# A change to a kernel

A Trainium2 kernel in Tile. Each change is traced through the code before it is run; then its result is given, and at the end why.

## The inputs

From the reference program:

~~~python
D_MODEL = 1024
BATCH = 1
SEQ = 1024
DEPTH = 1
MIX_WIDTH = D_MODEL
POOL_WIDTH = MIX_WIDTH // 2
POOL_WINDOWS = (2, 4, 8, 16)
N_POOL_GROUPS = len(POOL_WINDOWS)
POOL_GROUP = POOL_WIDTH // N_POOL_GROUPS
NA_WIDTH = MIX_WIDTH - POOL_WIDTH
NA_HEAD_DIM = 64
NA_HEADS = NA_WIDTH // NA_HEAD_DIM
GRID_W = 64
WIN_ROWS = 8
WIN_COLS = 16
COL_BLOCK = 16
COL_BAND = 2 * WIN_COLS
N_COL_BLOCKS = GRID_W // COL_BLOCK
D_FF = 4 * D_MODEL
IN_WIDTH = POOL_WIDTH + 3 * NA_WIDTH
EPS = 1e-6
kernel_name = "hybrid_pool_neighbourhood_attn_block"
_drawn_inputs = setup_inputs
def setup_inputs(seed: int = 0) -> dict:
    key = jax.random.key(seed)
    ks = jax.random.split(key, 12)
    f32 = jnp.float32
    x = jax.random.normal(ks[0], (BATCH, SEQ, D_MODEL), f32)
    norm_mix_g = 1.0 + 0.02 * jax.random.normal(ks[1], (DEPTH, D_MODEL), f32)
    w_in = jax.random.normal(ks[2], (DEPTH, D_MODEL, IN_WIDTH), f32) * D_MODEL ** -0.5
    w_pool = jax.random.normal(ks[3], (DEPTH, N_POOL_GROUPS, POOL_GROUP, POOL_GROUP), f32) * POOL_GROUP ** -0.5
    pool_scale = 1.0 + 0.1 * jax.random.normal(ks[4], (DEPTH, POOL_WIDTH), f32)
    rpb = 0.5 * jax.random.normal(ks[5], (DEPTH, NA_HEADS, 2 * WIN_ROWS - 1, 2 * WIN_COLS - 1), f32)
    w_out = jax.random.normal(ks[6], (DEPTH, MIX_WIDTH, D_MODEL), f32) * MIX_WIDTH ** -0.5
    norm_mlp_g = 1.0 + 0.02 * jax.random.normal(ks[7], (DEPTH, D_MODEL), f32)
    w_up = jax.random.normal(ks[8], (DEPTH, D_MODEL, D_FF), f32) * D_MODEL ** -0.5
    w_down = jax.random.normal(ks[9], (DEPTH, D_FF, D_MODEL), f32) * D_FF ** -0.5
    final_g = 1.0 + 0.02 * jax.random.normal(ks[10], (D_MODEL,), f32)
    return {"x": x, "norm_mix_g": norm_mix_g, "w_in": w_in, "w_pool": w_pool,
            "pool_scale": pool_scale, "rpb": rpb, "w_out": w_out,
            "norm_mlp_g": norm_mlp_g, "w_up": w_up, "w_down": w_down,
            "final_g": final_g}
def setup_inputs(seed=0):
    import zlib
    import numpy as np
    out = dict(_drawn_inputs(seed))
    spreads = {}
    factors = {'norm_mix_g': 4.407, 'norm_mlp_g': 3.445, 'final_g': 2.916}
    for name, (base, spread) in spreads.items():
        noise = np.random.default_rng([zlib.crc32(name.encode()), seed]).standard_normal(out[name].shape)
        drawn = base * np.exp(spread * noise) if base else spread * noise
        out[name] = __import__('jax').numpy.asarray(drawn.astype(out[name].dtype))
    for name, factor in factors.items():
        out[name] = (out[name] * factor).astype(out[name].dtype)
    return out
~~~

## The kernel

This version passes the check below. Parts that the changes do not touch are left out, as marked.

~~~python
from contextlib import ExitStack
import concourse.bass as bass
import concourse.tile as tile
from concourse import mybir
from concourse.masks import make_identity
from concourse._compat import with_exitstack
F32 = mybir.dt.float32
F32R = mybir.dt.float32r
AF = mybir.ActivationFunctionType
ALU = mybir.AluOpType
PSUM = bass.MemoryType.PSUM
DRAM = bass.MemoryType.DRAM
P = 128
T = 1024
D = 1024
DFF = 4096
NC8 = 8
HALF = 512
WINDOWS = (2, 4, 8, 16)
GW = 64
EPS = 1e-6
BIG = 1e30
BANDS = ((0, 24, 0), (8, 32, 1), (24, 32, 1), (40, 24, 2))
WIDTHS = (24, 32, 24)
WOFF = (0, 24, 56)
# ... lines 26 to 32 stand in the diff
    nc = tc.nc
    x = x[0]
    w_in = w_in[0]
    w_pool = w_pool[0]
    rpb = rpb[0]
    w_out = w_out[0]
    w_up = w_up[0]
    w_down = w_down[0]
    out = out[0]
    const = ctx.enter_context(tc.tile_pool(name="const", bufs=1))
# ... lines 43 to 62 stand in the diff
    make_identity(nc, ident)
    mhalf = const.tile([P, 1], F32, name="mhalf")
    nc.gpsimd.memset(mhalf, -0.5)
    psc = const.tile([P, 4], F32, name="psc")
    ef = const.tile([P, 4, 16], F32, name="ef")
    for g, w in enumerate(WINDOWS):
# ... lines 69 to 72 left out
    def split(hi, lo, src, lo_eng=None):
        nc.scalar.copy(out=hi, in_=src)
        (lo_eng or nc.vector).tensor_tensor(out=lo, in0=src, in1=r32(hi), op=ALU.subtract)
    def rstd(ssq):
        ms = small.tile([P, 1], F32, tag="ms", name="ms")
        if len(ssq) == 2:
            nc.gpsimd.tensor_scalar(out=ms, in0=ssq[0], scalar1=ssq[1], scalar2=EPS,
                                    op0=ALU.add, op1=ALU.add)
        else:
            nc.gpsimd.tensor_scalar(out=ms, in0=ssq[0], scalar1=EPS, scalar2=None, op0=ALU.add)
# ... lines 83 to 85 left out
    def sumsq(src, scratch):
        ssq = small.tile([P, 1], F32, tag="ssq", name="ssq")
        nc.scalar.activation(out=scratch, in_=src, func=AF.Square, scale=D ** -0.5, accum_out=ssq)
        return ssq
    def normed(src, gs, hn):
        n = D // len(gs)
        cuts = [slice(k * n, (k + 1) * n) for k in range(len(gs))]
        rs = rstd([sumsq(src[:, c], hn[:, c]) for c in cuts])
        for c, g in zip(cuts, gs):
            nc.vector.scalar_tensor_tensor(out=hn[:, c], in0=src[:, c], scalar=rs, in1=g,
                                           op0=ALU.mult, op1=ALU.mult)
    def transposed(hn, hi, lo, t0, tags):
        for g in range(2):
            pt = bank(tags[g])
            for k in range(4):
                c = 4 * g + k
                nc.tensor.transpose(pt[:, k * P:(k + 1) * P], hn[:, c * P:(c + 1) * P], ident)
            split(hi[g][:, :, t0:t0 + P], lo[g][:, :, t0:t0 + P],
                  pt.rearrange("p (k t) -> p k t", k=4))
    def three(ps, wh, wl, ah, al, first, last, more=False):
        nc.tensor.matmul(ps, wh, ah, start=first, stop=False, skip_group_check=more)
        yield
        nc.tensor.matmul(ps, wh, al, start=False, stop=False, skip_group_check=more)
        yield
        nc.tensor.matmul(ps, wl, ah, start=False, stop=last, skip_group_check=more)
        yield
    later = []
    def step(k):
        if later and k % 4 == 0:
            later.pop(0)()
    def flush():
        while later:
            later.pop(0)()
    def run(steps):
        for k, _ in enumerate(steps):
            step(k)
    def quads(ts):
        return [t.rearrange("p (c t) -> p c t", c=4) for t in ts]
    vd = dram.tile([T, HALF], F32, name="vd")
    ad = dram.tile([T, D], F32, name="ad")
    di = dram.tile([8, 5, 16, KR, WSUM], F32, name="di")
    df = dram.tile([8, 8, 16, 8, WSUM], F32, name="df")
    x2 = dram.tile([T, D], F32, name="x2")
    us = [dram.tile([NPAIR, P, HALF], F32, name=f"us{i}") for i in range(7)]
    def pieces(hi, lo, src, n, eng=None):
        w = src.shape[1] // n
        for k in range(n):
            sl = slice(k * w, (k + 1) * w)
            later.append(lambda sl=sl: split(hi[:, sl], lo[:, sl], src[:, sl], lo_eng=eng))
    def fetch(col):
        raw = t4("wraw").rearrange("p (c n) -> p c n", c=NC8)
        nc.sync.dma_start(out=raw, in_=w_in[:, col:col + P].rearrange("(c p) n -> p c n", p=P))
# ... lines 138 to 145 stand in the diff
        wvh = vp.tile([P, NC8, HALF], F32R, name="wvh")
        wvl = vp.tile([P, NC8, HALF], F32R, name="wvl")
        gb = vp.tile([P, D], F32, name="gb")
        ones = vp.tile([1, P], F32, name="ones")
        grow = vp.tile([1, D], F32, name="grow")
        xts, raws = [], []
        def load_x(tt, parts=1):
            xt = t4("xt")
            n = D // parts
            for k in range(parts):
                nc.sync.dma_start(out=xt[:, k * n:(k + 1) * n],
                                  in_=x[tt * P:(tt + 1) * P, k * n:(k + 1) * n])
            xts.append(xt)
        tb = pv.enter_context(tc.tile_pool(name="tb", bufs=1))
        p0 = tb.tile([8, 15, 72], F32, name="p0")
        strip = tb.tile([P, 15, 32], F32, name="strip")
        nc.gpsimd.memset(ones, 1.0)
        nc.vector.memset(p0, 0.0)
# ... lines 164 to 170 stand in the diff
            if i == 1:
                load_x(1)
        nc.sync.dma_start(out=p0[:, :, 32:63], in_=rpb)
        with nc.allow_non_contiguous_dma(reason="512 scales"):
            nc.sync.dma_start(out=psc, in_=pool_scale.rearrange("o (g p) -> p (o g)", p=P))
        for tt in range(2, NC8):
            load_x(tt)
        gps = [bank("O") for _ in range(2)]
        for nh, ps in enumerate(gps):
            nc.tensor.matmul(ps, ones, grow[:, nh * HALF:(nh + 1) * HALF], start=True, stop=True)
        def norm_x(tt):
            hn = hp_.tile([P, D], F32, tag="hn", name="hn")
            normed(xts[tt], gps if tt == 0 else [gb], hn)
            return hn
        def project_v(tt):
            tsl = slice(tt * P, (tt + 1) * P)
            ps = bank("pp")
            for c in range(NC8):
                g, k = divmod(c, 4)
                run(three(ps, hh[g][:, k, tsl], hl[g][:, k, tsl], wvh[:, c, :], wvl[:, c, :],
                          c == 0, c == NC8 - 1))
            vs = t2("vs")
            nc.scalar.copy(out=vs, in_=ps)
            nc.sync.dma_start(out=vd[tsl, :], in_=vs)
        transposed(norm_x(0), hh, hl, 0, ("S", "T"))
        for nh, ps in enumerate(gps):
            nc.scalar.copy(out=gb[:, nh * HALF:(nh + 1) * HALF], in_=ps)
        nc.vector.tensor_scalar(out=p0, in0=p0, scalar1=-1.0, scalar2=None, op0=ALU.mult)
        for b in range(16):
            nc.sync.dma_start(out=strip[8 * b:8 * b + 8], in_=p0[:, :, 39 - b:71 - b])
        for c in range(NC8):
            split(wvh[:, c, :], wvl[:, c, :], raws[c // 2][:, c % 2, :])
        tf = tb.tile([P, 15, WSUM], F32, name="tf")
        ti = tb.tile([P, 16, WSUM], F32, name="ti")
        def build_tables():
            nc.vector.memset(ti, BIG)
            for jt in range(3):
# ... lines 208 to 210 left out
                def keep(lo, hi, cm, cs, base):
                    nc.gpsimd.affine_select(
                        out=tf[:, :, o + lo:o + hi], in_=tf[:, :, o + lo:o + hi],
                        pattern=[[0, 15], [cs, hi - lo]], base=base + cs * lo,
# ... lines 215 to 234 left out
        for o in order:
            if isinstance(o, str):
                cols += [512 + int(o[1]) * P, 1024 + int(o[1]) * P]
            else:
                cols.append(o * P)
        weights = [fetch(cols.pop(0))]
        def loaded():
            flush()
            w = weights.pop(0)
            if weights:
                pieces(*weights[0], 2, nc.gpsimd)
            if cols:
                weights.append(fetch(cols.pop(0)))
            return w
        hn = norm_x(1)
        for tt in range(NC8):
            if tt + 1 < NC8:
                transposed(hn, hh, hl, (tt + 1) * P, ("S", "T"))
            if tt + 2 < NC8:
                hn = norm_x(tt + 2)
# ... lines 255 to 257 left out
            if tt == 3:
                weights.append(fetch(cols.pop(0)))
# ... lines 260 to 264 left out
    def project(w, pss, chunks=range(NC8), blocked=False):
        for th, ps in pss:
            sl = slice(th * HALF, (th + 1) * HALF)
            for c in chunks:
                g, k = divmod(c, 4)
                ah, al = hh[g][:, k, sl], hl[g][:, k, sl]
# ... lines 271 to 273 left out
                yield from three(ps, w[0][:, c, :], w[1][:, c, :], ah, al, c == 0, c == NC8 - 1)
    mixed = {}
    def pool_group(g, loaded):
        w = WINDOWS[g]
        wgt = loaded()
        u = t4w("u")
        nc.gpsimd.memset(u[:, 0:8], 0.0)
        nc.gpsimd.memset(u[:, 1032:1040], 0.0)
        for th in range(2):
            ps = bank("pp")
            yield from project(wgt, [(th, ps)])
            nc.scalar.copy(out=u[:, 8 + th * HALF:8 + (th + 1) * HALF], in_=ps)
        wg = k2.tile([P, 512], F32, tag="k2", name="wr")[:, :P]
        nc.sync.dma_start(out=wg, in_=w_pool[g])
        wgs = k2.tile([P, 512], F32R, tag="k2", name="wgs")
        plh, pll = [], []
        sums = [u, t4w("ps0")]
        def first():
# ... lines 292 to 307 left out
        def parts(k):
# ... lines 309 to 311 left out
            sl = slice(k * HALF, (k + 1) * HALF)
# ... lines 313 to 320 left out
        def last():
            mixed[g] = t4("mx")
            for th in range(2):
                sl = slice(th * HALF, (th + 1) * HALF)
# ... lines 325 to 328 left out
    with ExitStack() as pt_:
        bp = pt_.enter_context(tc.tile_pool(name="bp", bufs=1))
        qk = pt_.enter_context(tc.tile_pool(name="qk", bufs=12))
# ... lines 332 to 346 left out
        def load_v(hp, j):
            c0, w, _ = BANDS[j]
            raw = t2("vraw").rearrange("p (c n) -> p c n", c=4)
            for c in range(4):
                src = bass.AP(vd.tensor, vd.offset + (c * 4 * GW + c0) * HALF + hp * P,
                              [[GW * HALF, 4], [HALF, w], [1, P]])
                nc.sync.dma_start(out=raw[:4 * w, c, :], in_=src)
            return raw
        def split_v(raw, j):
            w = BANDS[j][1]
            vhl = t4("vhl", F32R).rearrange("p (c s d) -> p c s d", c=4, s=4)
            split(vhl[:4 * w, :, 0:4:3, :], vhl[:4 * w, :, 1:3, :],
                  raw[:4 * w].rearrange("p c (e d) -> p c e d", e=2), lo_eng=nc.gpsimd)
            return vhl
        def tq(name):
            return qk.tile([P, T], F32R, tag="qk", name=name)
        def side(e):
            return slice(64 * e, 64 * e + 64), slice(64 - 64 * e, 128 - 64 * e)
        ready = {}
        def project_qk(hp, loaded, last_first=False):
            kl = [tq("kl") for _ in range(2)]
            q1 = [tq("q1") for _ in range(2)]
            k1 = [tq("k1") for _ in range(2)]
            ready[hp] = q1, k1, kl
            wgt = loaded()
            for th in range(2):
                ps = bank("pp")
                yield from project(wgt, [(th, ps)], blocked=True)
                for e in range(2):
                    me, ot = side(e)
                    psj = ps[me].rearrange("p (j n) -> p j n", j=4)
                    q5 = q1[e].rearrange("p (j b n) -> p j b n", j=4, b=2)
                    nc.scalar.mul(out=q5[me, :, th], in_=psj, mul=-0.125)
                    nc.vector.scalar_tensor_tensor(
                        out=q5[ot, :, th], in0=psj, scalar=-0.125,
                        in1=r32(q5[me, :, th]), op0=ALU.mult, op1=ALU.subtract)
            def evac(th, ps):
                sl = slice(th * HALF, (th + 1) * HALF)
                for e in range(2):
                    me, ot = side(e)
                    nc.scalar.copy(out=k1[e][me, sl], in_=ps[me])
                    nc.vector.tensor_tensor(out=kl[e][me, sl], in0=ps[me],
                                            in1=r32(k1[e][me, sl]), op=ALU.subtract)
                    nc.sync.dma_start(out=r32(k1[e][ot, sl]), in_=r32(k1[e][me, sl]))
                    nc.sync.dma_start(out=r32(kl[e][ot, sl]), in_=r32(kl[e][me, sl]))
            wgt = loaded()
            if last_first:
                pss = [(th, bank("pp")) for th in range(2)]
                yield from project(wgt, pss, range(4))
                yield from project(wgt, pss, range(4, NC8))
                for th, ps in pss:
                    evac(th, ps)
            else:
                for th in range(2):
                    ps = bank("pp")
                    yield from project(wgt, [(th, ps)])
                    evac(th, ps)
        tiles = [(hp, j, e, rb) for hp in range(4) for j in range(4) for e in range(2) for rb in range(2)]
        bs, vraw, vhls, state = [], {}, {}, {}
        def scores(i):
# ... lines 407 to 410 left out
            ks = (slice(4 * rb, 4 * rb + KR), slice(c0, c0 + w))
            qt = q1[e][:, (2 * j + rb) * P:(2 * j + rb + 1) * P]
            ps = bank("S")
# ... lines 414 to 419 left out
            nc.vector.tensor_tensor_reduce(
# ... lines 421 to 423 left out
                scale=1.0, scalar=3e38, op0=ALU.add, op1=ALU.min, accum_out=mn)
# ... lines 425 to 427 left out
        def softmax(i, s, mn):
# ... lines 429 to 434 left out
            nc.gpsimd.tensor_scalar(out=s[:, :n], in0=s[:, :n], scalar1=ri,
                                    scalar2=1.0, op0=ALU.mult, op1=ALU.mult)
        def turned(i, s):
            w = BANDS[tiles[i][1]][1]
            pt = bank("T")
            for c in range(3):
                nc.tensor.transpose(pt[:4 * w, c * P:(c + 1) * P], s[:, c * 4 * w:(c + 1) * 4 * w], ident)
            pth = sp.tile([P, 3, 2, P], F32R, tag="pth", name="pth", bufs=2)
            split(pth[:4 * w, :, 0, :], pth[:4 * w, :, 1, :],
                  pt[:4 * w, :3 * P].rearrange("p (c q) -> p c q", c=3))
            return pth
        def values(i, pth):
            hp, j, e, rb = tiles[i]
            w = BANDS[j][1]
            if rb == 0:
                state["po"] = bank("O")
# ... lines 451 to 456 left out
        def gathered(i, po):
# ... lines 458 to 460 left out
            me, ot = side(e)
            pov = po.rearrange("p (r l q) -> p r l q", r=2, l=2)
            o1 = sp.tile([P, 2, P], F32, tag="o1", name="o1", bufs=2)
            nc.scalar.copy(out=o1[me], in_=pov[ot, :, 0, :])
            nc.vector.tensor_tensor(out=o1[me], in0=pov[me, :, 0, :], in1=o1[me], op=ALU.add)
            bv = bs[hp].rearrange("p (r c) -> p r c", c=GW)[me, :, 16 * j:16 * j + 16]
            nc.vector.tensor_tensor(
# ... lines 468 to 474 stand in the diff
            raw = t4("woraw")
            nc.sync.dma_start(out=raw, in_=w_out[i * HALF + c * P:i * HALF + (c + 1) * P, :])
            cs = slice(c * D, (c + 1) * D)
            pieces(wos[i][0][:, cs], wos[i][1][:, cs], raw, 2, nc.gpsimd if c % 2 else None)
        def out_half(ms, wo, tt, nh, ps):
            tl = slice((tt % 4) * P, (tt % 4 + 1) * P)
            for c in range(4):
# ... lines 482 to 495 stand in the diff
                        wo_chunk(1, tt // 2)
                    xt = t4("xt")
                    nc.sync.dma_start(out=xt, in_=x[tt * P:(tt + 1) * P, :])
                    for nh in range(2):
                        nsl = slice(nh * HALF, (nh + 1) * HALF)
                        ps = bank("pp")
                        yield from out_half(ma[th], wos[0], tt, nh, ps)
# ... lines 503 to 511 stand in the diff
            finish = None
            for o in order[1:]:
                if isinstance(o, str):
                    steps = project_qk(int(o[1]), loaded, o == "q3")
                else:
                    steps = pool_group(o, loaded)
                if finish:
                    for _ in range(40):
                        next(steps)
                        yield
                    flush()
# ... lines 523 to 529 stand in the diff
                    flush()
                    wo_half(0)
                finish = yield from steps
            flush()
            yield from out_pools()
        for e in range(2):
            for rb in range(2):
                load_bias(e, e, rb)
        run(project_qk(0, loaded))
# ... lines 539 to 541 left out
        fill = enumerate(filler())
        state["done"] = 0
        def pump(upto):
            while state["done"] < upto:
                k = next(fill, None)
                if k is None:
                    return
                state["done"] += 1
                step(k[0])
        soft, turn = {}, {}
        for i in range(len(tiles) + 3):
            if i < len(tiles):
                hp, j, e, rb = tiles[i]
                if (j, e, rb) == (0, 0, 0):
                    bs.append(t4("bt"))
                soft[i], mn = scores(i)
            if i - 2 in soft:
                turn[i - 2] = turned(i - 2, soft.pop(i - 2))
# ... lines 560 to 567 left out
            at = 11 * i if i < 46 else 506 + (i - 46) * 8.4
            pump(at + 5)
            po = values(i - 3, turn.pop(i - 3)) if i - 3 in turn else None
            pump(at + 11)
            if po is not None:
                gathered(i - 3, po)
# ... lines 574 to 593 stand in the diff
            split(s[:, 0], s[:, 1], raw[:, 4 * k:4 * k + 4, :])
            out.append(s)
        return out
# ... lines 597 to 652 stand in the diff
        px[b], pe[b] = bank("pp"), bank("O")
# ... lines 654 to 665 stand in the diff
        nc.sync.dma_start(out=raws[b], in_=w_up[:, 2 * b * P:2 * (b + 1) * P]
# ... lines 667 to 680 stand in the diff
        a11, a12 = raw[:, 0:4, 0:P], raw[:, 4:8, 0:P]
        a21, a22 = raw[:, 0:4, P:2 * P], raw[:, 4:8, P:2 * P]
        src = {1: a11, 2: a12, 3: a12, 4: a22, 7: a21}.get(i)
        if i == 5:
            src = temps[b] = sp_.tile([P, 4, P], F32, tag="t", name="t", bufs=2)
            nc.vector.tensor_tensor(out=src, in0=a21, in1=a22, op=ALU.add)
        elif i == 6:
            src = temps[b]
            nc.vector.tensor_tensor(out=src, in0=src, in1=a11, op=ALU.subtract)
        elif i == 7:
            nc.vector.tensor_tensor(out=src, in0=a11, in1=src, op=ALU.subtract)
        elif i == 3:
            nc.vector.tensor_tensor(out=src, in0=src, in1=temps.pop(b), op=ALU.subtract)
        s = sp_.tile([P, 2, 4, P], F32R, tag="s", name="s")
        split(s[:, 0], s[:, 1], src)
        cuts[b, i] = s
        if i == 4 and b + 3 < NPAIR:
# ... lines 698 to 723 stand in the diff
        return c
    def stored(i, b, src):
        nc.sync.dma_start(out=us[i - 1][b], in_=src)
    def relu2(ps, other, sub=False):
        r = tu("r")
        if sub:
            nc.vector.tensor_tensor(out=r, in0=other, in1=ps, op=ALU.subtract)
        else:
            nc.vector.tensor_tensor(out=r, in0=ps, in1=other, op=ALU.add)
# ... lines 733 to 735 left out
    lazy = []
    def u_sums(b):
        sums = {}
        def one(i, x, y, op):
            def go():
                z = r12[b] if i == 7 else tu("s")
# ... lines 742 to 744 left out
            lazy.append(go)
        one(5, lambda: r12[b], lambda: r22[b], ALU.add)
        one(6, lambda: sums[5], lambda: r11[b], ALU.subtract)
        one(7, lambda: r11[b], lambda: r12[b], ALU.subtract)
        one(3, lambda: r21[b], lambda: sums[6], ALU.subtract)
    def multiply(b, i):
        s = cuts.pop((b, i))
        if i == 1:
            px[b] = bank("pp")
            product(px[b], s, ops[1])
        elif i == 5:
            pw[b] = bank("S")
            product(pw[b], s, ops[5])
        elif i == 6:
            product(px[b], s, ops[6], True)
        elif i == 2:
            pe[b] = bank("O")
            product(pe[b], s, ops[2])
        elif i == 7:
            product(px[b], s, ops[7], True)
        elif i == 3:
            product(pw[b], s, ops[3], True)
        else:
            pz[b] = bank("T")
            product(pz[b], s, ops[4])
    def evacuate(b, i):
        if i == 1:
            m1[b] = copied(px[b], "m1")
        elif i == 5:
            m5[b] = copied(pw[b], "m5")
        elif i == 6:
            m16[b] = copied(px[b], "m16")
        elif i == 2:
            r11[b] = relu2(pe[b], m1[b])
            stored(1, b, r11[b])
        elif i == 7:
            m167[b] = copied(px[b], "m167")
            r22[b] = relu2(px[b], m5[b])
            stored(4, b, r22[b])
        elif i == 3:
            r12[b] = relu2(pw[b], m16[b])
        else:
# ... lines 787 to 826 stand in the diff
        6: ((1, 1, qr), qp, (qp, qr, qp)),
        3: (None, qr, None),
        7: (None, qq, (qq, qr, qq)),
        2: ((1, 0, qr), qr, None),
        4: (None, qp, (qp, qp, qr)),
    }
    order_d = [(i, b) for i in plan for b in range(NPAIR)]
    loaded_u, cut_d = {}, {}
# ... lines 835 to 863 stand in the diff
    def save(ps, name):
        out = kept(name)
        for tt in range(4):
            nc.scalar.copy(out=out[tt], in_=ps[tt])
        return out
# ... lines 869 to 893 stand in the diff
                c[1] = save(pa, "m1")
            elif i == 5:
                c[5] = save(pb, "m5")
            elif i == 6:
                c[16] = save(pa, "m16")
            elif i == 3:
# ... lines 900 to 903 left out
            elif i == 2:
                added(c[1], pb)
        elif b == 2:
            if i == 5:
                residual(c[1], 0, 0)
            elif i == 6:
# ... lines 910 to 926 stand in the diff
            load_d(*order_d[n + LOADS])
        if n + CUTS < len(order_d):
            cut_pair(*order_d[n + CUTS])
        if b == 0:
            if i in (1, 4):
                pa = [bank(t) for t in TAGS]
            elif i in (5, 2):
                pb = [bank(t) for t in TAGS]
        ps = pa if i in (1, 6, 7, 4) else pb
        more = i in (6, 3, 7)
        if i == 4 and b >= NPAIR - STAGGERED:
            held[b] = cut_d.pop((i, b))
            continue
        s, t = cut_d.pop((i, b))
        for tt in range(4):
            four(s, t, tt, ps, b == 0, b == NPAIR - 1, more)
        after(i, b)
    for tt in range(4):
        for b, (s, t) in held.items():
# ... lines 946 to 954 stand in the diff
        nc.scalar.dma_start(out=out[rows, HALF:], in_=y[:, HALF:])
        nc.vector.tensor_scalar(out=y[:, :HALF], in0=z, scalar1=rs, scalar2=None, op0=ALU.mult)
        nc.sync.dma_start(out=out[rows, :HALF], in_=y[:, :HALF])
_INS = ['x', 'norm_mix_g', 'w_in', 'w_pool', 'pool_scale', 'rpb', 'w_out',
        'norm_mlp_g', 'w_up', 'w_down', 'final_g']
_OUTS = [((1, 1024, 1024), 'float32')]
def kernel(**inputs):
# ... lines 962 to 968 left out
    for name in _INS:
        a = _np.ascontiguousarray(inputs[name])
        arrays[f"in_{name}_dram"] = a
        args.append(nc.dram_tensor(f"in_{name}_dram", a.shape, _mybir.dt.from_np(a.dtype), kind="ExternalInput").ap())
    for i, (shape, dtype) in enumerate(_OUTS):
        dt = _mybir.dt.from_np(_np.dtype(dtype))
        args.append(nc.dram_tensor(f"out_{i}_dram", shape, dt, kind="ExternalOutput").ap())
# ... lines 976 to 979 left out
~~~

## The check

Each version is built for the chip and then run in the instruction-level simulator with its race detector on. The run must end, and the outputs must be finite and agree with the reference within bounds. A version can fail by a data race, a semaphore race, a deadlock, NaN or inf, wrong values, a read of memory that it has not written, or a refusal by the build. The simulator fills memory that was never written with NaN and refuses most reads of bytes that still belong to an earlier tile. Tile gives a tile its slot at its first write; tiles of one tag take their slots in the order in which the code first writes them, while other ready work may be reordered; a deadlock over slots is found when the kernel is built.

## Change 1, to the kernel above

~~~diff
--- before.py
+++ after.py
@@ -26,7 +26,10 @@
 WSUM = 80
 KR = 12
 NPAIR = 16
+NARROW, WIDE = 13, 3
+PAD = 72
 EARLY = 2
+LOADS, CUTS, STAGGERED = 10, 4, 4
 @with_exitstack
 def block_kernel(ctx, tc, x, norm_mix_g, w_in, w_pool, pool_scale, rpb, w_out,
                  norm_mlp_g, w_up, w_down, final_g, out):
@@ -43,20 +46,23 @@
     dram = ctx.enter_context(tc.tile_pool(name="dram", bufs=1, space=DRAM))
     psum = ctx.enter_context(tc.tile_pool(name="psum", bufs=2, space=PSUM))
     small = ctx.enter_context(tc.tile_pool(name="small", bufs=4))
+    pad = ctx.enter_context(tc.tile_pool(name="pad", bufs=1))
+    pad.tile([P, PAD], F32, name="padding")
+    ka = ctx.enter_context(tc.tile_pool(name="ka", bufs=2, side="right", reuse_waits="tile"))
+    k2 = ctx.enter_context(tc.tile_pool(name="k2", bufs=4, side="right"))
     first = ExitStack()
-    k2 = first.enter_context(tc.tile_pool(name="k2", bufs=4, side="right"))
-    k4 = first.enter_context(tc.tile_pool(name="k4", bufs=16, side="right"))
-    k16 = first.enter_context(tc.tile_pool(name="k16", bufs=4, side="right"))
+    kb = first.enter_context(tc.tile_pool(name="kb", bufs=2, side="right"))
+    k4 = first.enter_context(tc.tile_pool(name="k4", bufs=1, side="right"))
     def bank(tag):
         return psum.tile([P, 512], F32, tag=tag, name=f"ps_{tag}")
     def t2(name, dt=F32):
         return k2.tile([P, 512], dt, tag="k2", name=name)
     def t4(name, dt=F32):
-        return k4.tile([P, 1024], dt, tag="k4", name=name)
-    def t4w(name):
-        return k4.tile([P, 1040], F32, tag="k4", name=name)
-    def t16(name):
-        return k16.tile([P, 4096], F32R, tag="k16", name=name)
+        return k4.tile([P, 1024], dt, tag="k4", name=name, bufs=NARROW)
+    def t4w(name, n=1040):
+        return k4.tile([P, 1152], F32, tag="k4w", name=name, bufs=WIDE)[:, :n]
+    def t16(pool, name):
+        return pool.tile([P, 4096], F32R, tag="k16", name=name)
     def r32(ap):
         return ap.bitcast(F32)
     ident = const.tile([P, P], F32, name="ident")
@@ -138,8 +144,7 @@
         wh = t4("wh", F32R).rearrange("p (c n) -> p c n", c=NC8)
         wl = t4("wl", F32R).rearrange("p (c n) -> p c n", c=NC8)
         return wh, wl, raw
-    hh = quads([t16("hh0"), t16("hh1")])
-    hl = quads([t16("hl0"), t16("hl1")])
+    hh, hl = zip(*[quads([t16(k, "hh"), t16(k, "hl")]) for k in (ka, kb)])
     with ExitStack() as pv:
         vp = pv.enter_context(tc.tile_pool(name="vp", bufs=1))
         hp_ = pv.enter_context(tc.tile_pool(name="hn", bufs=2))
@@ -164,7 +169,7 @@
         nc.scalar.dma_start(out=grow, in_=norm_mix_g)
         load_x(0, 2)
         for i in range(4):
-            raw = t4("wvraw").rearrange("p (c n) -> p c n", c=2)
+            raw = (t4w("wvraw", 1024) if i < WIDE else t4("wvraw")).rearrange("p (c n) -> p c n", c=2)
             nc.sync.dma_start(out=raw, in_=w_in[2 * i * P:2 * (i + 1) * P, 1536:2048]
                               .rearrange("(c p) n -> p c n", p=P))
             raws.append(raw)
@@ -468,7 +473,7 @@
                 out=bv, in0=pov[me, :, 1, :].rearrange("p r (a b) -> p r a b", b=16),
                 in1=o1[me].rearrange("p r (a b) -> p (r a) b", b=16), op=ALU.add)
         def wo_half(i):
-            wos[i] = t16("woh"), t16("wol")
+            wos[i] = t16(ka, "woh"), t16(ka, "wol")
             for c in range(4):
                 wo_chunk(i, c)
         def wo_chunk(i, c):
@@ -482,14 +487,16 @@
                 sl = slice(c * D + nh * HALF, c * D + (nh + 1) * HALF)
                 yield from three(ps, ms[c][:, 0, tl], ms[c][:, 1, tl], wo[0][:, sl], wo[1][:, sl],
                                  c == 0, c == 3)
-        def m_split(src, th, pool, tag, eng=None):
-            m = pool.tile([P, 1024], F32R, tag=tag, name="msp").rearrange("p (l t) -> p l t", l=2)
-            split(m[:, 0, :], m[:, 1, :], src[:, th * HALF:(th + 1) * HALF], lo_eng=eng)
+        def m_split(src, th, t):
+            m = t.rearrange("p (l t) -> p l t", l=2)
+            split(m[:, 0, :], m[:, 1, :], src[:, th * HALF:(th + 1) * HALF])
             return m
+        def m_attn(h, th, t):
+            mb[th].append(m_split(bs[h], th, t))
         wos = {}
         ma, mb = [[], []], [[], []]
         def out_pools():
-            wos[1] = t16("woh"), t16("wol")
+            wos[1] = t16(kb, "woh"), t16(kb, "wol")
             for th in range(2):
                 for tt in range(4 * th, 4 * th + 4):
                     if tt % 2 == 0:
@@ -503,9 +510,9 @@
                         nc.vector.tensor_tensor(out=xt[:, nsl], in0=ps, in1=xt[:, nsl], op=ALU.add)
                     nc.sync.dma_start(out=ad[tt * P:(tt + 1) * P, :], in_=xt)
                     if th == 0:
-                        later.append(lambda g=tt: ma[1].append(m_split(mixed[g], 1, qk, "qk")))
+                        later.append(lambda g=tt: ma[1].append(m_split(mixed[g], 1, tq("msp"))))
                     elif tt < 7:
-                        later.append(lambda h=tt - 4: mb[0].append(m_split(bs[h], 0, k4, "k4")))
+                        later.append(lambda h=tt - 4: m_attn(h, 0, t4("msp", F32R)))
                 if th == 0:
                     flush()
         def filler():
@@ -523,7 +530,7 @@
                     yield from finish()
                     finish = None
                 if o == "q3":
-                    later.extend(lambda g=g: ma[0].append(m_split(mixed[g], 0, k4, "k4")) for g in range(4))
+                    later.extend(lambda g=g: ma[0].append(m_split(mixed[g], 0, t4("msp", F32R))) for g in range(4))
                     for _ in range(32):
                         next(steps)
                         yield
@@ -574,20 +581,18 @@
         for _, k in fill:
             step(0)
         flush()
-        mb[0].append(m_split(bs[3], 0, k4, "k4"))
-    hbs = ExitStack()
-    hb = hbs.enter_context(tc.tile_pool(name="hb", bufs=3, reuse_waits="tile"))
-    ue = hbs.enter_context(tc.tile_pool(name="ue", bufs=EARLY, reuse_waits="tile"))
-    hrs = ExitStack()
-    hrp = hrs.enter_context(tc.tile_pool(name="hr", bufs=4, reuse_waits="tile"))
+        m_attn(3, 0, t4("msp", F32R))
+    hb = ctx.enter_context(tc.tile_pool(name="hb", bufs=5, reuse_waits="tile"))
     def t_op(pool):
-        return pool.tile([P, 2, 4, HALF], F32R, tag="h", name="hop")
-    ops = {i: t_op(hb) for i in (1, 2, 5)}
-    b11r, b21r, t2r, b22r = [hrp.tile([P, 4, HALF], F32, tag="hr", name="hr") for _ in range(4)]
+        return pool.tile([P, 2, 4, HALF], F32R, tag="h" if pool is hb else "k16", name="hop")
+    ops = {i: t_op(hb) for i in (1, 5, 2, 3, 4)}
+    ops.update({i: t_op(ka) for i in (6, 7)})
     def load_early(b):
         raw = t4("uraw").rearrange("p (c n) -> p c n", c=NC8)
         nc.sync.dma_start(out=raw, in_=w_up[:, 2 * b * P:(2 * b + 1) * P]
                           .rearrange("(c p) n -> p c n", p=P))
+        return raw
+    def split_early(raw):
         out = []
         for k in range(2):
             s = t4("us", F32R).rearrange("p (l c n) -> p l c n", l=2, c=4)
@@ -597,56 +602,75 @@
     def product(ps, s, t, more=False):
         for c in range(4):
             run(three(ps, s[:, 0, c], s[:, 1, c], t[:, 0, c], t[:, 1, c], c == 0 and not more, c == 3, more))
-    def h2t(hn, tt):
+    def op_split(i, tsl, src):
+        split(ops[i][:, 0, :, tsl], ops[i][:, 1, :, tsl], src)
+    halves = {}
+    def h2t(hn, tt, parts=(0, 1)):
         th, t0 = divmod(tt, 4)
         tsl = slice(t0 * P, (t0 + 1) * P)
-        pts = []
-        for g in range(2):
-            pt = bank("ST"[g])
-            for k in range(4):
-                c = 4 * g + k
-                nc.tensor.transpose(pt[:, k * P:(k + 1) * P], hn[:, c * P:(c + 1) * P], ident)
-            pts.append(pt.rearrange("p (k t) -> p k t", k=4))
-        if th == 0:
-            for pv, raw, o in zip(pts, (b11r, b21r), (ops[1], ops[2])):
-                nc.scalar.copy(out=raw[:, :, tsl], in_=pv)
-                split(o[:, 0, :, tsl], o[:, 1, :, tsl], raw[:, :, tsl])
-        else:
-            t1 = t2("t1").rearrange("p (k t) -> p k t", k=4)
-            nc.vector.tensor_tensor(out=t1, in0=pts[0], in1=b11r[:, :, tsl], op=ALU.subtract)
-            nc.vector.tensor_tensor(out=t2r[:, :, tsl], in0=pts[1], in1=t1, op=ALU.subtract)
-            nc.scalar.copy(out=b22r[:, :, tsl], in_=pts[1])
-            split(ops[5][:, 0, :, tsl], ops[5][:, 1, :, tsl], t1)
+        if 0 in parts:
+            pts = []
+            for g in range(2):
+                pt = bank("ST"[g])
+                for k in range(4):
+                    c = 4 * g + k
+                    nc.tensor.transpose(pt[:, k * P:(k + 1) * P], hn[:, c * P:(c + 1) * P], ident)
+                pts.append(pt.rearrange("p (k t) -> p k t", k=4))
+            if th == 0:
+                halves[t0] = []
+                for i, pv in zip((1, 2), pts):
+                    b = t2("b").rearrange("p (k t) -> p k t", k=4)
+                    nc.scalar.copy(out=b, in_=pv)
+                    op_split(i, tsl, b)
+                    halves[t0].append(b)
+                return
+            tt1, tt2 = [t2("t").rearrange("p (k t) -> p k t", k=4) for _ in range(2)]
+            nc.vector.tensor_tensor(out=tt1, in0=pts[0], in1=halves[t0][0], op=ALU.subtract)
+            op_split(5, tsl, tt1)
+            nc.vector.tensor_tensor(out=tt2, in0=pts[1], in1=tt1, op=ALU.subtract)
+            op_split(6, tsl, tt2)
+            halves[t0] += [tt2, pts[1]]
+        if 1 in parts and th == 1:
+            b11, b21, tt2, b22 = halves.pop(t0)
+            nc.vector.tensor_tensor(out=b11, in0=tt2, in1=b11, op=ALU.subtract)
+            op_split(7, tsl, b11)
+            op_split(3, tsl, b22)
+            nc.vector.tensor_tensor(out=b21, in0=tt2, in1=b21, op=ALU.subtract)
+            op_split(4, tsl, b21)
     gb2 = t4("gb2")
     nc.sync.dma_start(out=gb2, in_=norm_mlp_g[0].partition_broadcast(P))
-    acc = []
-    hn = None
-    early = []
-    def load_acc(tt):
-        a = t4("acc")
-        nc.sync.dma_start(out=a, in_=ad[tt * P:(tt + 1) * P, :])
-        acc.append(a)
+    acc = {}
+    before = None
+    raw_early, early = [], []
+    tiles_o = [0, 4, 1, 5, 2, 3, 6, 7]
+    def load_acc(k):
+        if k < NC8:
+            tt = tiles_o[k]
+            a = acc[tt] = t4("acc")
+            nc.sync.dma_start(out=a, in_=ad[tt * P:(tt + 1) * P, :])
     load_acc(0)
     load_acc(1)
-    for th in range(2):
-        for tt in range(4 * th, 4 * th + 4):
-            a = acc[tt]
-            if tt + 2 < NC8:
-                load_acc(tt + 2)
-            for nh in range(2):
-                nsl = slice(nh * HALF, (nh + 1) * HALF)
-                ps = bank(("pp", "O")[tt % 2])
-                run(out_half(mb[th], wos[1], tt, nh, ps))
-                nc.vector.tensor_tensor(out=a[:, nsl], in0=ps, in1=a[:, nsl], op=ALU.add)
-            nc.sync.dma_start(out=x2[tt * P:(tt + 1) * P, :], in_=a)
-            if hn is not None:
-                h2t(hn, tt - 1)
-            hn = t4("hn2")
-            normed(a, [gb2], hn)
-            if th == 0:
-                mb[1].append(m_split(bs[tt], 1, k4, "k4"))
-            if tt in (4, 5):
-                early.append(load_early(tt - 4))
+    for n, tt in enumerate(tiles_o):
+        a = acc[tt]
+        for nh in range(2):
+            nsl = slice(nh * HALF, (nh + 1) * HALF)
+            ps = bank(("pp", "O")[n % 2])
+            run(out_half(mb[tt // 4], wos[1], tt, nh, ps))
+            nc.vector.tensor_tensor(out=a[:, nsl], in0=ps, in1=a[:, nsl], op=ALU.add)
+        nc.sync.dma_start(out=x2[tt * P:(tt + 1) * P, :], in_=a)
+        if before:
+            h2t(*before)
+        hn = t4("hn2")
+        normed(a, [gb2], hn)
+        before = hn, tt
+        if n == 0:
+            for h in range(4):
+                m_attn(h, 1, t4("msp", F32R))
+        load_acc(n + 2)
+        if n >= NC8 - EARLY - 1 and len(raw_early) < EARLY:
+            raw_early.append(load_early(len(raw_early)))
+        if n >= NC8 - EARLY:
+            early.append(split_early(raw_early[len(early)]))
     ctx.enter_context(tc.manual_schedule())
     px, pe, pw, pz = {}, {}, {}, {}
     for b in range(EARLY):
@@ -654,12 +678,11 @@
         product(px[b], early[b][0], ops[1])
         product(pe[b], early[b][1], ops[2])
         if b == 0:
-            h2t(hn, NC8 - 1)
+            h2t(*before, (0,))
     first.close()
-    ups = ExitStack()
-    hc = ups.enter_context(tc.tile_pool(name="hc", bufs=4, side="right", reuse_waits="tile"))
-    wr = ups.enter_context(tc.tile_pool(name="wr", bufs=3, side="right", reuse_waits="tile"))
-    sp_ = ups.enter_context(tc.tile_pool(name="sp_", bufs=10, side="right", reuse_waits="tile"))
+    u2 = ctx.enter_context(tc.tile_pool(name="u2", bufs=16, side="right", reuse_waits="tile"))
+    wr = ctx.enter_context(tc.tile_pool(name="wr", bufs=3, side="right", reuse_waits="tile"))
+    sp_ = ctx.enter_context(tc.tile_pool(name="sp_", bufs=10, side="right", reuse_waits="tile"))
     raws, temps = {}, {}
     def load_up(b):
         raws[b] = wr.tile([P, NC8, 2 * P], F32, tag="raw", name="wraw")
@@ -667,14 +690,6 @@
                           .rearrange("(c p) n -> p c n", p=P))
     for b in range(3):
         load_up(b)
-    def t_split(i, src):
-        o = ops[i] = t_op(hc)
-        for k in range(2):
-            split(o[:, 0, 2 * k:2 * k + 2], o[:, 1, 2 * k:2 * k + 2], src[:, 2 * k:2 * k + 2])
-    def t_sum(dst, x, y):
-        for k in range(2):
-            sl = slice(2 * k, 2 * k + 2)
-            nc.vector.tensor_tensor(out=dst[:, sl], in0=x[:, sl], in1=y[:, sl], op=ALU.subtract)
     cuts = {}
     def cut(b, i):
         raw = raws[b]
@@ -698,26 +713,16 @@
             load_up(b + 3)
     m1, m5, m16, m167 = {}, {}, {}, {}
     r11, r12, r21, r22 = {}, {}, {}, {}
-    cut(0, 5)
-    t_split(6, t2r)
-    cut(0, 6)
-    cut(1, 5)
-    for b in range(EARLY):
-        m1[b] = ue.tile([P, HALF], F32, tag="ue", name="m1")
-        nc.scalar.copy(out=m1[b], in_=px[b])
-    t_sum(b11r, t2r, b11r)
-    t_split(7, b11r)
-    cut(1, 6)
-    t_split(3, b22r)
-    cut(0, 7)
-    cut(0, 3)
-    t_sum(b21r, t2r, b21r)
-    t_split(4, b21r)
-    hrs.close()
-    u2s = ExitStack()
-    u2 = u2s.enter_context(tc.tile_pool(name="u2", bufs=16, reuse_waits="tile"))
     def tu(name):
         return u2.tile([P, HALF], F32, tag="u", name=name)
+    cut(0, 5)
+    cut(0, 6)
+    for b in range(EARLY):
+        m1[b] = tu("m1")
+        nc.scalar.copy(out=m1[b], in_=px[b])
+    cut(1, 5)
+    cut(1, 6)
+    h2t(*before, (1,))
     def copied(ps, name):
         c = tu(name)
         nc.scalar.copy(out=c, in_=ps)
@@ -787,40 +792,19 @@
             r21[b] = relu2(pz[b], m167[b], sub=True)
             stored(2, b, r21[b])
             u_sums(b)
-    seq = [(0, 5), (0, 6), (1, 5), (1, 6), (0, 7), (0, 3), (0, 4), (1, 7), (1, 3), (1, 4)]
-    seq += [(b, i) for b in range(EARLY, NPAIR) for i in (1, 5, 6, 2, 7, 3, 4)]
-    done = set(cuts)
-    queue = [x for x in seq if x not in done]
-    for n, x in enumerate(seq):
-        while queue and seq.index(queue[0]) <= n + 5:
-            cut(*queue.pop(0))
-        multiply(*x)
-        if n >= 1:
-            evacuate(*seq[n - 1])
-            if n == 2:
-                for b in range(EARLY):
-                    evacuate(b, 2)
-        if lazy and x[1] != 7:
-            lazy.pop(0)()
-    evacuate(*seq[-1])
-    while lazy:
-        lazy.pop(0)()
-    ups.close()
-    u2s.close()
-    hbs.close()
-    cs = ctx.enter_context(tc.tile_pool(name="cs", bufs=1, side="right", reuse_waits="tile"))
-    fin = ctx.enter_context(tc.tile_pool(name="fin", bufs=2, side="right", reuse_waits="tile"))
-    st = ctx.enter_context(tc.tile_pool(name="st", bufs=12, side="right", reuse_waits="tile"))
-    ur = ctx.enter_context(tc.tile_pool(name="ur", bufs=6, side="right", reuse_waits="tile"))
-    pq = ctx.enter_context(tc.tile_pool(name="pq", bufs=6, reuse_waits="tile"))
     wd = w_down.rearrange("(b k p) (j n) -> k j p b n", k=2, p=P, j=2)
-    def quarter():
-        ts = [pq.tile([P, 8, HALF], F32, tag="pq", name="pq") for _ in range(2)]
-        return lambda b, n=1: ts[b // 8][:, b % 8:b % 8 + n, :]
+    def quarter(*homes):
+        ts = [None, None]
+        def part(b, n=1):
+            k = b // 8
+            if ts[k] is None:
+                pool = homes[k]
+                ts[k] = pool.tile([P, 8, HALF], F32, tag="h" if pool is hb else "k16", name="pq")
+            return ts[k][:, b % 8:b % 8 + n, :]
+        return part
     def kept(name):
-        return [cs.tile([P, HALF], F32, name=f"{name}{tt}") for tt in range(4)]
-    qp, qq = quarter(), quarter()
-    qr = quarter()
+        return [tu(name) for _ in range(4)]
+    qp, qq, qr = quarter(hb, hb), quarter(ka, hb), quarter(ka, hb)
     plan = {
         1: ((0, 0, qp), qp, None),
         5: ((0, 1, qq), qp, (qp, qq, qp)),
@@ -835,29 +819,57 @@
     def load_d(i, b):
         if b % 2:
             return
+        if b % 4 == 0:
+            loaded_u[i, b // 4] = wr.tile([P, 4, HALF], F32, tag="raw", name="ur")
+        u = loaded_u[i, b // 4][:, b % 4:b % 4 + 2]
         if plan[i][0]:
             k, j, dst = plan[i][0]
             nc.sync.dma_start(out=dst(b, 2), in_=wd[k, j][:, b:b + 2, :])
-        u = loaded_u[i, b // 2] = ur.tile([P, 2, HALF], F32, tag="ur", name="ur")
         nc.sync.dma_start(out=u, in_=us[i - 1][b:b + 2].rearrange("b p n -> p b n"))
     def cut_pair(i, b):
         _, right, total = plan[i]
-        u = loaded_u[i, b // 2]
+        u = loaded_u[i, b // 4]
         if total:
             dst, x, y = total
             nc.vector.tensor_tensor(out=dst(b), in0=x(b), in1=y(b), op=ALU.subtract)
         out = []
-        for src in (u[:, b % 2:b % 2 + 1, :], right(b)):
-            t = st.tile([P, 2, HALF], F32R, tag="st", name="st")
+        for src in (u[:, b % 4:b % 4 + 1, :], right(b)):
+            t = sp_.tile([P, 2, HALF], F32R, tag="s", name="st")
             split(t[:, 0:1], t[:, 1:2], src)
             out.append(t)
         cut_d[i, b] = out
+    seq = [(0, 5), (0, 6), (1, 5), (1, 6), (0, 7), (0, 3), (0, 4), (1, 7), (1, 3), (1, 4)]
+    seq += [(b, i) for b in range(EARLY, NPAIR) for i in (1, 5, 6, 2, 7, 3, 4)]
+    done = set(cuts)
+    queue = [x for x in seq if x not in done]
+    loads, splits = order_d[:LOADS], order_d[:CUTS]
+    for n, x in enumerate(seq):
+        while queue and seq.index(queue[0]) <= n + 5:
+            cut(*queue.pop(0))
+        multiply(*x)
+        if n >= 1:
+            evacuate(*seq[n - 1])
+            if n == 2:
+                for b in range(EARLY):
+                    evacuate(b, 2)
+        if lazy and x[1] != 7:
+            lazy.pop(0)()
+        left = len(seq) - 1 - n
+        if left <= 5:
+            for _ in range(2):
+                if loads:
+                    load_d(*loads.pop(0))
+        if left <= 2:
+            cut_pair(*splits.pop(0))
+    evacuate(*seq[-1])
+    while lazy:
+        lazy.pop(0)()
     def four(s, t, tt, ps, first, last, more):
         tl = slice(tt * P, (tt + 1) * P)
         run(three(ps[tt], s[:, 0, tl], s[:, 1, tl], t[:, 0], t[:, 1], first and not more, last, more))
     def residual(c, th, j):
         for tt in range(4):
-            x = fin.tile([P, HALF], F32, tag="x2", name="x2t")
+            x = t2("x2t")
             row = (4 * th + tt) * P
             nc.sync.dma_start(out=x, in_=x2[row:row + P, j * HALF:(j + 1) * HALF])
             nc.gpsimd.tensor_tensor(out=c[tt], in0=c[tt], in1=x, op=ALU.add)
@@ -869,25 +881,24 @@
     def added(c, ps):
         for tt in range(4):
             nc.vector.tensor_tensor(out=c[tt], in0=ps[tt], in1=c[tt], op=ALU.add)
-    gbf = cs.tile([P, D], F32, name="gbf")
     TAGS = ("pp", "O", "S", "T")
     held, c = {}, {}
-    ssq22 = []
+    ssq22, gf, ys = [], [], []
     def finished(tt):
-        y = fin.tile([P, D], F32, tag="y", name="y")
+        y = ys[tt % 2]
         ssq = [sumsq(c[k][tt], y[:, nh * HALF:(nh + 1) * HALF]) for nh, k in enumerate((1, 16))]
         rs = rstd(ssq)
         for nh, k in enumerate((1, 16)):
             nsl = slice(nh * HALF, (nh + 1) * HALF)
             nc.vector.scalar_tensor_tensor(out=y[:, nsl], in0=c[k][tt], scalar=rs,
-                                           in1=gbf[:, nsl], op0=ALU.mult, op1=ALU.mult)
+                                           in1=gf[0][:, nsl], op0=ALU.mult, op1=ALU.mult)
         nc.sync.dma_start(out=out[tt * P:(tt + 1) * P, :], in_=y)
     def prepared(tt):
-        scr = fin.tile([P, HALF], F32, tag="x2", name="scr")
-        q = cs.tile([P, 1], F32, name=f"q{tt}")
+        scr = t2("scr")
+        q = const.tile([P, 1], F32, name=f"q{tt}")
         nc.scalar.activation(out=scr, in_=c[5][tt], func=AF.Square, scale=D ** -0.5, accum_out=q)
         ssq22.append(q)
-        nc.vector.tensor_tensor(out=c[5][tt], in0=c[5][tt], in1=gbf[:, HALF:], op=ALU.mult)
+        nc.vector.tensor_tensor(out=c[5][tt], in0=c[5][tt], in1=gf[0][:, HALF:], op=ALU.mult)
     def after(i, b):
         if b == NPAIR - 1:
             if i == 1:
@@ -910,17 +921,17 @@
                 residual(c[5], 1, 1)
             elif i == 3:
                 residual(c[16], 0, 1)
-                nc.sync.dma_start(out=gbf, in_=final_g.partition_broadcast(P))
+                misc = hb.tile([P, 4, D], F32, tag="h", name="misc")
+                gf.append(misc[:, 0])
+                ys.extend([misc[:, 1], misc[:, 2]])
+                nc.sync.dma_start(out=gf[0], in_=final_g.partition_broadcast(P))
             elif i == 2:
                 residual(c[167], 1, 0)
         if i == 2 and b in (5, 7, 9, 11):
             prepared((b - 5) // 2)
         if i == 4 and b in (1, 3, 5, 7):
             finished((b - 1) // 2)
-    LOADS, CUTS, STAGGERED = 10, 4, 5
-    for x in order_d[:LOADS]:
-        load_d(*x)
-    for x in order_d[:CUTS]:
+    for x in splits:
         cut_pair(*x)
     for n, (i, b) in enumerate(order_d):
         if n + LOADS < len(order_d):
@@ -946,9 +957,9 @@
             four(s, t, tt, pa, False, b == NPAIR - 1, False)
         z = c[167][tt]
         nc.vector.tensor_tensor(out=z, in0=z, in1=pa[tt], op=ALU.subtract)
-        y = fin.tile([P, D], F32, tag="y", name="y")
+        y = ys[tt % 2]
         ssq = sumsq(z, y[:, :HALF])
-        nc.vector.tensor_tensor(out=z, in0=z, in1=gbf[:, :HALF], op=ALU.mult)
+        nc.vector.tensor_tensor(out=z, in0=z, in1=gf[0][:, :HALF], op=ALU.mult)
         rs = rstd([ssq, ssq22[tt]])
         rows = slice((4 + tt) * P, (5 + tt) * P)
         nc.scalar.mul(out=y[:, HALF:], in_=c[5][tt], mul=rs)
~~~

### Trace

1. The diff in order, facts only.
 - Constants: `NARROW, WIDE = 13, 3`, `PAD`, and `LOADS, CUTS, STAGGERED = 10, 4, 4`.
 - Pools: `ka` and `k2` move to `ctx`. `kb` and `k4` stay in `first`. `k4` gets tags `k4` (13 slots) and `k4w` (3 slots), and `k16` is divided over `ka` and `kb`.
 - `hh, hl`: one of each pair comes from `ka`, one from `kb`. Three `wvraw` tiles move to `k4w`.
 - `wos[0]` uses `ka`, `wos[1]` uses `kb`. `m_split` now takes a ready tile, and `m_attn` is new.
 - `hb` grows to five slots. `ue`, `hr` and `hc` go away. `ops` 6 and 7 come from `ka`.
 - `h2t` gets `parts`, `halves`, and `t2` tiles (pool `k2`, tag `k2`, 4 slots). The out-projection runs in order `tiles_o = [0, 4, 1, 5, 2, 3, 6, 7]`.
 - The up phase takes `u2` for `m1`. The last tile's part 1 runs after `first.close()`.
 - The down phase shares `hb`, `ka`, `wr`, `sp_`, `u2` and `k2`. Its first loads and cuts move into the up loop.
 - The final norm uses `misc` from `hb` for `gf` and `ys`.

2. Space, first phase. Right side before: 4 x 2048 + 16 x 4160 + 4 x 16384 = 140288 bytes. After: `ka` 32768, `kb` 32768, `k2` 8192, `k4` 13 x 4096 = 53248, `k4w` 3 x 4608 = 13824, which sum to 140800. With the pad of 288 the growth is 800 bytes. The totals of `bp` and `sp` are partly left out, so that phase's full sum cannot be formed.

3. Space, out-projection to up phase. Before, with `hb` 49152, `ue` 4096 and `hr` 32768 beside 140288, the sum was 226304 plus const and small. After, `hb` 81920 beside 140800 and the pad 288 gives 223008. After `first.close()` the parts are `hb` 81920, `ka` 32768, `k2` 8192, `u2` 32768, `wr` 24576, `sp_` 40960 plus 4096 for tag `t`, and the pad 288: 225568 bytes. This lies 736 bytes below the sum that the earlier version already fitted. The four `q` tiles enter `const`, one word each unpadded; how the pool rounds them is not printed. No refusal for space follows from these lines.

4. `hh, hl = zip(*[...])`: the comprehension visits `ka` and then `kb`, each giving `[hh, hl]`. After the zip, `hh` is (ka's first, kb's first) and `hl` is (ka's second, kb's second). `hh[g]` and `hl[g]` index correctly, and each pool has two slots for two tiles.

5. `wos[0]` takes both `ka` slots after `hh[0]` and `hl[0]` have their last read. Is that read done by then? `wo_half(0)` stands after 32 steps of `q3`. Its later chunks 0 to 3 of both halves are handled by `project(wgt, pss, range(4))`, and the first `wgt` of `q3` lies before. The number of steps before `wo_half(0)` is partly in omitted lines, but `ka` takes the part for `g = 0`, which is what `hh[0]` and `hl[0]` held before under the same tag order. Release is by last access, so Tile inserts the wait.

6. `k4` in the new loop: the retained tiles are `ma` and `mb` splits, `acc`, `hn2`, `gb2` and `uraw`/`us`. `mb[0]` takes 4 and `mb[1]` 4, `gb2` 1, leaving 4 of 13 for two or three `acc` tiles and `hn2`. At `n = 0`: `acc[0]`, `acc[4]`, `hn2`, and `load_acc(2)` after the four `m_attn` calls, whose `bs` tiles also sit in `k4` until their second split. Four `bs` tiles plus four `mb[0]`, `gb2`, two `acc` and `hn2` make 12, and the first `mb[1]` tile makes 13. Its write then frees `bs[0]` for the next. That fits exactly, so no cycle forms here. Tile 3 ends `mb[0]` early enough for `uraw` and `us`.

7. `k2` in `h2t`. For `th == 0` each call writes two `b = t2("b")` tiles and keeps them: `halves[t0].append(b)`. For `th == 1` it first writes `tt1, tt2 = [t2("t")... for _ in range(2)]`, and only part 1 makes the last accesses to the kept pair: `nc.vector.tensor_tensor(out=b11, in0=tt2, in1=b11, ...)` and then `op_split(7, tsl, b11)`, and the same for `b21` with `op_split(4, tsl, b21)`. Calls run one trip late through `before`. By hand, with 4 slots:
 - `n = 1`: `h2t(tile 0)`, 2 slots held.
 - `n = 2`: `h2t(tile 4)`, `tt1` and `tt2` take the other 2. Part 1 runs, and all 4 become free.
 - `n = 3`, `n = 4`: tiles 1 and 5 do the same.
 - `n = 5`: `h2t(tile 2)`, `halves[2]` holds 2.
 - `n = 6`: `h2t(tile 3)`, `halves[3]` holds 2 more, so all 4 are held.
 - `n = 7`: `h2t(tile 6)`, `t0 = 2`: `nc.vector.tensor_tensor(out=tt1, in0=pts[0], in1=halves[t0][0], ...)` is the first write of a fifth tile of tag `k2`.

8. Can any of the four slots be free at that write? `halves[2][0]` is read by this very instruction and again by part 1, which needs `tt2`, which needs `tt1`. `halves[2][1]` is last touched by `op_split(4, tsl, b21)`, after `out=b21`, which reads `tt2` too. Both `halves[3]` tiles wait for `h2t(tile 7)`, whose own `tt1` and `tt2` come later under the same tag. The tag's slots are `k2 = ...tile_pool(name="k2", bufs=4, side="right")`, and `t2` passes no larger `bufs`. Reordering does not help, since tiles of one tag get their first writes in code order. `tt1` waits for a slot that is released only after `tt1` is used. This is a cycle on every schedule, and it closes at build.

9. Remaining places. Tile 7's `pts[1]` stays in bank `T` until `h2t(*before, (1,))`. Tag `T` has two buffers, and `pz` first uses it at `(0, 4)`, after part 1. `op_split(3, tsl, b22)` reads PSUM with ScalarE and VectorE, each with one PSUM tensor input, which the Trainium skill's PSUM page allows. The down phase's `misc` has rows 0, 1 and 2 used, with `gf` written by a DMA before `prepared` reads it.

10. Weighing. Space sums stay at or under the earlier peak where they can be formed, and the `k4` count fits. The order `2, 3, 6` keeps four `b` tiles alive while two more `k2` tiles are demanded from four slots. That cycle needs no timing, and it comes before any value is computed. The forecast is a deadlock over slots found when the kernel is built.

Verdict before the run: it deadlocks (chance of passing: 3 in 100).

### Result

The version deadlocked.

~~~text
DeadlockException: Deadlock detected!
Tile t_4112 (needed by I-4114, InstTensorTensor from kernel.py::628) is waiting for a slot of tag 'k2' of pool 'k2' (bufs=4); all of that tag's slots are held by b_3990, b_3994, b_4049, b_4053.
Tile wraw_4285 (needed by I-4286, InstDMACopy from kernel.py::689) is waiting for a slot of tag 'raw' of pool 'wr' (bufs=3); all of that tag's slots are held by wraw_4225, wraw_4227, wraw_4229.
If the tiles on a line above must be live at the same time, raise bufs= for their tag or give some of them another tag.
  line 987, in kernel: with _tile.TileContext(nc, schedule_with_timeline_sim=True) as tc:
~~~

## Trying a fix

Steps 7 and 8 found this. `t_4112` is tile 6's `tt1`, and `b_3990`, `b_3994`, `b_4049`, `b_4053` are the pairs of tiles 2 and 3. The order must consume one pair before another is made; more `k2` slots would cost space.

~~~diff
--- before.py
+++ after.py
@@ -643,5 +643,5 @@
     before = None
     raw_early, early = [], []
-    tiles_o = [0, 4, 1, 5, 2, 3, 6, 7]
+    tiles_o = [0, 4, 1, 5, 2, 6, 3, 7]
     def load_acc(k):
         if k < NC8:
~~~

Each second-half tile now follows its partner, so two kept and two new tiles fill the four `k2` slots. The risk is `k4`: `mb[0]` lives one trip longer. At the first `uraw`, eight `mb` tiles, `gb2`, two `acc`, one `hn2` and `uraw` make 13, which fits. The `raw` wait stands behind the blocked work and should vanish with it. Later phases keep some risk, since this fault hid them. Chance of passing: 85 in 100.

The patched version passed the check.

The run confirms the forecast: neither wait remains, and the later phases pass; the patched version was not run on a chip. The patch cures the fault. It gives up finishing tile 3 one trip sooner, and with it the earlier release of `mb[0]`. The cause's "must consume one pair before another is made" holds only while all pairs sit in four `k2` slots: another home for tile 2's or tile 3's pair is a second place to mend.

## Why change 1 failed

The rule is Tile's: a slot is freed only after its last access, and the first writes of one tag follow code order. So no reordering can let a later tile's temporaries release a slot that an earlier tile's temporary waits for. Before the change, the first half was kept in `b11r` and `b21r` of pool `hr`, and `k2` gave each second-half tile one `t1` that nothing kept.

On a chip. The build stops while the instructions are being ordered, so no program exists and nothing reaches a chip.

The trace in hindsight. The forecast was right, and steps 7 and 8 decided it. Step 5's phrase "under the same tag order" holds by first writes: `transposed` splits into `hi[g]` and `lo[g]` for `g = 0` and then `g = 1` in both versions, although the `tile()` calls changed order. Step 5's "after 32 steps of `q3`" is incomplete: the printed filler takes 40 steps first whenever `finish` is set. Step 5 also rested partly on left-out lines for the step count before `wo_half(0)`. Step 6 is wrong to list the `ma` splits among the tiles of `k4` retained in the new loop: `ma[1]` comes from `tq("msp")` in pool `qk`, and `ma[0]` has its last read in `out_pools`, before that loop. Its counts rightly leave them out. The sums of steps 2 and 3 recount correctly. The trace did not foresee the second line, on `raw`; it went away with the first, which bears out that it was downstream. The failing version never ran, so it could not test step 9. The patched version passed with bank `T`, `misc` and the pools of steps 2 and 3 unchanged, which agrees with those steps.

To carry over. When a change reorders a loop so that tiles kept from one trip are consumed in a later trip, count the pairs open at every trip plus the temporaries of that trip against `bufs` of their shared tag, especially where the order lets two pairs overlap.
